# A change to a kernel

A Trainium2 kernel in raw Bass. Each change is traced through the code before it is run; then its result is given, and at the end why.

## The inputs

From the reference program:

~~~python
D_MODEL = 1024
BATCH = 1
SEQ = 512
DEPTH = 4
N_MIXERS = 3
N_A = (DEPTH + 2) // 3
N_B = (DEPTH + 1) // 3
N_C = DEPTH // 3
NORM_EPS = 1e-5
RWKV_HEAD = 64
RWKV_HEADS = D_MODEL // RWKV_HEAD
LORA_W = 64
LORA_A = 64
LORA_V = 32
LORA_G = 128
GN_EPS = 64e-5
CONV_WIDTH = 31
CONV_CH = D_MODEL
MLA_HEADS = 16
QK_NOPE = 64
QK_ROPE = 32
V_DIM = 64
Q_LORA = 384
KV_LORA = 256
ROPE_THETA = 10000.0
Q_BLOCK = 128
D_FF = 4 * D_MODEL
kernel_name = "hybrid_rwkv7_conformer_mla_trunk"
~~~

The reference program's inputs, by name, type and shape:

~~~text
x: float32 [1, 512, 1024]
positions: int32 [1, 512]
norm_mix: float32 [4, 1024]
norm_ffn: float32 [4, 1024]
norm_final: float32 [1024]
rw_mu: float32 [2, 6, 1024]
rw_wr: float32 [2, 1024, 1024]
rw_wk: float32 [2, 1024, 1024]
rw_wv: float32 [2, 1024, 1024]
rw_wo: float32 [2, 1024, 1024]
rw_w0: float32 [2, 1024]
rw_w1: float32 [2, 1024, 64]
rw_w2: float32 [2, 64, 1024]
rw_a0: float32 [2, 1024]
rw_a1: float32 [2, 1024, 64]
rw_a2: float32 [2, 64, 1024]
rw_g1: float32 [2, 1024, 128]
rw_g2: float32 [2, 128, 1024]
rw_kk: float32 [2, 1024]
rw_ka: float32 [2, 1024]
rw_rk: float32 [2, 16, 64]
rw_lnx_w: float32 [2, 1024]
rw_lnx_b: float32 [2, 1024]
rw_v0: float32 [1, 1024]
rw_v1: float32 [1, 1024, 32]
rw_v2: float32 [1, 32, 1024]
cv_w1: float32 [1, 1024, 2048]
cv_b1: float32 [1, 2048]
cv_dw: float32 [1, 31, 1024]
cv_bdw: float32 [1, 1024]
cv_ln_w: float32 [1, 1024]
cv_ln_b: float32 [1, 1024]
cv_w2: float32 [1, 1024, 1024]
cv_b2: float32 [1, 1024]
ml_wd: float32 [1, 1024, 672]
ml_gq: float32 [1, 384]
ml_wuq: float32 [1, 384, 1536]
ml_gkv: float32 [1, 256]
ml_wukv: float32 [1, 256, 2048]
ml_wo: float32 [1, 1024, 1024]
ff_w1: float32 [4, 1024, 4096]
ff_w2: float32 [4, 4096, 1024]
~~~

## The kernel

This version passes the check below. Parts that the changes do not touch are left out, as marked.

~~~python
from contextlib import ExitStack
import numpy as np
# ... lines 3 to 8 stand in the diff
AX_X = mybir.AxisListType.X
P = 128
SEQ, DM, DEPTH = 512, 1024, 4
NT = DM // P
HEAD = 64
CH = 64
NCH = SEQ // CH
LORA_W, LORA_A, LORA_V, LORA_G = 64, 64, 32, 128
TAPS = 31
PAD = TAPS - 1
D_FF = 4 * DM
FT = D_FF // P
HEADS, NOPE, ROPE, VDIM = 16, 64, 32, 64
QK = NOPE + ROPE
Q_LORA, KV_LORA = 384, 256
NORM_EPS, GN_EPS = 1e-5, 64e-5
# ... lines 25 to 30 stand in the diff
VECTORS = [
    [("rw_mu", 96), ("norm_mix", 32)],
    [("norm_ffn", 32), ("norm_final", 8), ("rw_w0", 16), ("rw_a0", 16), ("rw_kk", 16), ("rw_ka", 16),
     ("rw_rk", 16), ("rw_v0", 8)],
    [("rw_lnx_w", 16), ("rw_lnx_b", 16), ("cv_b1", 16), ("cv_bdw", 8), ("cv_ln_w", 8), ("cv_ln_b", 8),
     ("cv_b2", 8), ("ml_gq", 3), ("ml_gkv", 2)],
]
VEC_ROW = {}
for _g, _names in enumerate(VECTORS):
    _r = 0
# ... lines 41 to 45 left out
for _n, _w in [("ident", P), ("ones", P), ("pair", P), ("mask_g", P), ("mask_d", CH), ("mask_dt", CH),
               ("mask_et", CH), ("eye2", CH), ("cols", 8)]:
# ... lines 48 to 50 left out
def constants():
# ... lines 52 to 70 left out
    cols = np.zeros((P, 8))
# ... lines 72 to 74 left out
    cols[NOPE:NOPE + ROPE, 2] = np.tile(freq, 2)
# ... lines 76 to 80 left out
class Steps:
    def __init__(self, sem, known):
        self.sem, self.known, self.new = sem, known, {}
        self.count, self.loop_base, self.reg, self.per, self.stage = 0, None, None, 0, ""
    def mark(self, name):
        self.count += 1
        key = (self.stage, name)
        assert key not in self.new, key
        self.new[key] = (self.count, self.loop_base)
        return self.sem, 1
    def start_loop(self, reg):
        self.loop_base, self.reg = self.count, reg
    def end_loop(self, n):
        per = self.count - self.loop_base
        self.new[("per", self.loop_base)] = (per, None)
        self.count += per * (n - 1)
        self.loop_base = self.reg = None
    def at(self, name, i=None, stage=None):
# ... lines 99 to 104 left out
        return i * self.known[("per", base)][0] + value
    def __call__(self, name, i=None, stage=None):
        return self.sem, self.at(name, i, stage)
class Ring:
    def __init__(self, buf, landed):
        self.buf, self.landed = buf, landed
        self.loads = self.uses = 0
    def slot(self, s):
        return self.buf[:, s % SLOTS, :]
    def load(self, sp, view, src, last_use):
        if last_use:
# ... lines 116 to 121 stand in the diff
    with ctx:
        def sb(name, shape, dt=F32):
# ... lines 124 to 129 stand in the diff
        small = sb("small", [P, 1536])
        vec = sb("vec", [P, 3 * P])
        cst = sb("cst", [P, CONST_W])
        psum = ctx.enter_context(nc.psum_tensor("psum", [P, 8, 512], F32))
        def region(k):
            return arena[:, k, :].rearrange("p (t s) -> p t s", s=SEQ)
        def const(name, rows=P):
            at, w = CONSTS[name]
            return cst[0:rows, at:at + w]
        def col(name, j):
            g, r, _ = VEC_ROW[name]
# ... lines 141 to 146 stand in the diff
        act_s = Steps(sem("act_steps"), known.get("act", {}))
        dve_s = Steps(sem("dve_steps"), known.get("dve", {}))
        pool_s = Steps(sem("pool_steps"), known.get("pool", {}))
        everyone = {"pe": pe_s, "act": act_s, "dve": dve_s, "pool": pool_s}
        landed = [sem(f"weights_landed{s}") for s in range(SLOTS)]
        ring = Ring(ring_buf, landed)
        in_landed = sem("inputs_landed")
# ... lines 154 to 159 stand in the diff
        passed_pe, passed_pool = sem("passed_pe"), sem("passed_pool")
        class Banks:
            def __init__(self, jobs):
                self.names = [n for n, _ in jobs]
                self.who = dict(jobs)
            def bank(self, name):
                return psum[:, self.names.index(name) % 8, :]
            def free(self, name):
                k = self.names.index(name) - 8
                if k < 0:
                    return None
                before = self.names[k]
                return (act_s if self.who[before] == "act" else dve_s)("ev " + before)
# ... lines 173 to 175 left out
        def norm_act(act, tag, src, sq, scale=1.0 / DM, tiles=NT):
            for t in range(tiles):
                act.activation(sq[:, t, :], src[:, t, :], ACT.Square).then_inc(*act_s.mark(f"{tag} sq{t}"))
            act.wait_ge(*pe_s(f"{tag} sum"))
            act.activation(rstd, psum[:, 7, :], ACT.Sqrt, bias=eps, scale=scale).then_inc(*act_s.mark(f"{tag} root"))
        def norm_pe(pe, tag, sq, tiles=NT):
            for t in range(tiles):
                pe.wait_ge(*act_s(f"{tag} sq{t}"))
                mm = pe.matmul(psum[:, 7, :], const("ones"), sq[:, t, :], start=(t == 0), stop=(t == tiles - 1))
            mm.then_inc(*pe_s.mark(f"{tag} sum"))
        def norm_dve(dve, tag, src, dst, gain, tiles=NT):
            dve.wait_ge(*act_s(f"{tag} root"))
            dve.reciprocal(rstd, rstd).then_inc(*dve_s.mark(f"{tag} rstd"))
            dve.wait_ge(*dve_s(f"{tag} rstd"))
            for t in range(tiles):
                dve.scalar_tensor_tensor(dst[:, t, :], src[:, t, :], gain(t), rstd, ALU.mult,
# ... lines 192 to 197 stand in the diff
            wv = w.rearrange("(k p) n -> p k n", p=P)
            for s in range(SLOTS):
                ring.load(sp, cols_slot(s), wv[:, :, s * 256:(s + 1) * 256], last_use(s))
        def ffn_head(sp, layer, last_use):
            load_proj(sp, a["ff_w1"][layer][:, 0:SLOTS * 256], last_use)
# ... lines 203 to 223 stand in the diff
            for s in range(SLOTS):
                slot_landed(pe, s)
                for n in range(2):
                    job = f"{tag}{2 * s + n}"
                    if banks.free(job):
                        pe.wait_ge(*banks.free(job))
                    for k in range(NT):
                        if s == 0 and n == 0:
                            pe.wait_ge(*ready(k))
                        mm = pe.matmul(banks.bank(job), cols_slot(s)[:, k, n * P:(n + 1) * P], x[:, k, :],
                                       start=(k == 0), stop=(k == NT - 1))
                    mm.then_inc(*pe_s.mark(job))
            ring.uses += SLOTS
        def begin():
            stage("begin")
            x_in = arena[:, 2, :].rearrange("p (t d) -> p t d", d=DM)
            rows = arena[:, 3, 0:3 * P].rearrange("p (g c) -> p g c", c=P)
            with nc.Block() as block:
# ... lines 242 to 253 left out
                def _(pool):
                    pool.memset(lora[:], 0.0).then_inc(*pool_s.mark("clear"))
                @block.tensor
                def _(pe):
# ... lines 258 to 262 left out
                    for t in range(NT):
                        if t == 7:
                            pe.wait_ge(*act_s("vectors"))
                        for q in range(SEQ // P):
                            mm = pe.transpose(psum[:, t, q * P:(q + 1) * P], x_in[:, q, t * P:(t + 1) * P], const("ident"))
                        mm.then_inc(*pe_s.mark(f"x{t}"))
                @block.scalar
                def _(act):
                    act.wait_ge(*pe_s("vectors"))
                    for g, names in enumerate(VECTORS):
                        r = sum(k for _, k in names)
                        op = act.activation(vec[:, g * P:g * P + r], psum[:, 7, g * P:g * P + r], ACT.Copy)
                    op.then_inc(*act_s.mark("vectors"))
                    for t in range(0, NT, 2):
                        act.wait_ge(*pe_s(f"x{t}"))
                        act.activation(h[:, t, :], psum[:, t, :], ACT.Copy).then_inc(*act_s.mark(f"ev x{t}"))
                @block.vector
                def _(dve):
# ... lines 281 to 352 stand in the diff
            out_sb = arena[:, 2, :].rearrange("p (t d) -> p t d", d=DM)
            with nc.Block() as block:
                @block.tensor
                def _(pe):
                    norm_pe(pe, "n", sq)
                    for q in range(SEQ // P):
                        for half in range(2):
                            j = 2 * q + half
                            if j == 7:
                                pe.wait_ge(*act_s("n root"))
                            for t in range(4):
                                pe.wait_ge(*dve_s(f"n out{4 * half + t}"))
                                mm = pe.transpose(psum[:, j, t * P:(t + 1) * P],
                                                  u[:, 4 * half + t, q * P:(q + 1) * P], const("ident"))
                            mm.then_inc(*pe_s.mark(f"y{j}"))
                @block.scalar
                def _(act):
                    norm_act(act, "n", h, sq)
                    for j in range(0, 8, 2):
                        act.wait_ge(*pe_s(f"y{j}"))
                        act.activation(out_sb[:, j // 2, 0:512], psum[:, j, :], ACT.Copy).then_inc(*act_s.mark(f"y{j}"))
                @block.vector
                def _(dve):
                    norm_dve(dve, "n", h, u, lambda t: col("norm_final", t))
                    for j in range(1, 8, 2):
                        dve.wait_ge(*pe_s(f"y{j}"))
                        dve.tensor_copy(out_sb[:, j // 2, 512:1024], psum[:, j, :]).then_inc(*dve_s.mark(f"y{j}"))
                @block.sync
                def _(sp):
                    for q in range(SEQ // P):
                        sp.wait_ge(*act_s(f"y{2 * q}"))
                        sp.wait_ge(*dve_s(f"y{2 * q + 1}"))
                        sp.dma_start(a["out"][0, q * P:(q + 1) * P, :], out_sb[:, q, :]).then_inc(out_landed, 16)
                    sp.wait_ge(out_landed, 16 * (SEQ // P))
# ... lines 387 to 395 left out
        def rwkv_project(layer, m):
# ... lines 397 to 400 left out
            order = ["r", "k", "v", "w", "a", "g"]
# ... lines 402 to 408 left out
            w2, a2 = lora[0:LORA_W, 2048:3072], lora[0:LORA_A, 3072:4096]
# ... lines 410 to 416 left out
            with nc.Block() as block:
                @block.sync
                def _(sp):
# ... lines 420 to 435 left out
                    if not second:
                        sp.wait_ge(*act_s(f"ev v{NT - 1}"))
                        sp.dma_start(a["v_first"].rearrange("p (t s) -> p t s", s=SEQ), v).then_inc(v_stored, 16)
# ... lines 439 to 441 left out
                def _(pe):
# ... lines 443 to 469 left out
                    for t in range(NT):
                        pe.wait_ge(*banks.free(f"kk{t}"))
                        pe.wait_ge(*act_s(f"kk sq{t}"))
# ... lines 473 to 475 left out
                def _(act):
                    norm_act(act, "n", h, mixed[1])
                    def out(job, dst, func=ACT.Copy, **kw):
                        act.wait_ge(*pe_s(job))
                        act.activation(dst, banks.bank(job)[0:dst.shape[0]], func, **kw).then_inc(*act_s.mark(f"ev {job}"))
# ... lines 481 to 504 left out
                    for t in range(NT):
                        act.activation(kkn[:, t, :], k[:, t, :], ACT.Copy,
                                       scale=col("rw_kk", m * NT + t)).then_inc(*act_s.mark(f"kk{t}"))
# ... lines 508 to 581 left out
        def rwkv_scan(m):
# ... lines 583 to 636 left out
            def scalar_pass(act, i, new, old, prep, use):
# ... lines 638 to 640 left out
                if prep:
# ... lines 642 to 645 left out
                    act.activation(decay[:, :, 1:CH + 1], lw[:, :, new], ACT.Exp,
                                   scale=-DECAY).then_inc(*act_s.mark("decay"))
# ... lines 648 to 668 left out
            def vector_pass(dve, i, new, prep, use):
# ... lines 670 to 672 left out
                def turn(mark, dst, src):
# ... lines 674 to 734 left out
            def tensor_pass(pe, i, prep, use):
# ... lines 736 to 778 left out
                if use:
                    pe.wait_ge(*act_s("ev U1", i))
                    pe.sem_inc(passed_pe, 1)
                    for t in range(NT):
                        pe.matmul(b64(6)[:, t, :], state[:, t, :], ar[:, t, 2, :], start=True, stop=False,
                                  skip_group_check=True)
# ... lines 785 to 834 left out
            first, last = slice(0, CH), slice((NCH - 1) * CH, NCH * CH)
# ... lines 836 to 838 left out
                def _(pool):
                    for x, name in ((state, "state"), (uv, "uv"), (vst, "v")):
                        pool.memset(x[:], 0.0).then_inc(*pool_s.mark(f"zero {name}"))
                    pool.memset(decay[:, :, 0:1], 1.0).then_inc(*pool_s.mark("ones"))
                    pool.wait_ge(*pool_s("ones"))
                    gpsimd_pass(pool, None, first, True, False)
                @block.scalar
                def _(act):
                    act.wait_ge(*pool_s("ones"))
                    scalar_pass(act, None, first, None, True, False)
                @block.vector
                def _(dve):
                    vector_pass(dve, None, first, True, False)
                @block.tensor
                def _(pe):
                    tensor_pass(pe, None, True, False)
# ... lines 855 to 857 left out
                def _(pool):
                    with pool.Fori(0, NCH - 1) as i:
                        pool_s.start_loop(i)
                        gpsimd_pass(pool, i, bass.ds(i * CH + CH, CH), True, True)
                        pool_s.end_loop(NCH - 1)
                @block.scalar
                def _(act):
                    with act.Fori(0, NCH - 1) as i:
                        act_s.start_loop(i)
                        scalar_pass(act, i, bass.ds(i * CH + CH, CH), bass.ds(i * CH, CH), True, True)
                        act_s.end_loop(NCH - 1)
                @block.vector
                def _(dve):
                    with dve.Fori(0, NCH - 1) as i:
                        dve_s.start_loop(i)
                        vector_pass(dve, i, bass.ds(i * CH + CH, CH), True, True)
                        dve_s.end_loop(NCH - 1)
                @block.tensor
                def _(pe):
                    with pe.Fori(0, NCH - 1) as i:
                        pe_s.start_loop(i)
                        tensor_pass(pe, i, True, True)
                        pe_s.end_loop(NCH - 1)
# ... lines 881 to 883 left out
                def _(act):
                    scalar_pass(act, None, None, last, False, True)
                @block.vector
                def _(dve):
                    vector_pass(dve, None, None, False, True)
                @block.tensor
                def _(pe):
                    tensor_pass(pe, None, False, True)
        def rwkv_finish(layer, m):
            stage(f"finish{m}")
            y, bonus, gate, yc, sq, sd = region(5), region(6), region(2), region(7), region(3), region(4)
            banks = Banks([(f"mean{t}", "dve") for t in range(NT)] + [(f"var{t}", "act") for t in range(NT)]
                          + [(f"o{t}", "dve") for t in range(NT)])
            with nc.Block() as block:
                @block.sync
                def _(sp):
                    ffn_head(sp, layer, lambda s: pe_s(f"o{2 * s + 1}"))
# ... lines 901 to 912 left out
                def _(act):
                    for t in range(NT):
                        act.wait_ge(*dve_s(f"ev mean{t}"))
                        act.activation(sq[:, t, :], yc[:, t, :], ACT.Square).then_inc(*act_s.mark(f"sq{t}"))
                    for t in range(NT):
                        act.wait_ge(*pe_s(f"var{t}"))
                        act.activation(sd[:, t, :], banks.bank(f"var{t}"), ACT.Sqrt, bias=gn_eps,
                                       scale=1.0 / HEAD).then_inc(*act_s.mark(f"ev var{t}"))
# ... lines 921 to 940 left out
                def _(pool):
                    for t in range(NT):
                        pool.wait_ge(*dve_s(f"with bonus{t}"))
                        pool.tensor_tensor(y[:, t, :], yc[:, t, :], gate[:, t, :],
                                           ALU.mult).then_inc(*pool_s.mark(f"gated{t}"))
        def conv_glu(layer):
            stage("glu")
            sq = region(6)
            banks = Banks([(f"{x}{4 * turn + 2 * p + n}", "dve" if x == "a" else "act")
                           for turn in range(2) for p in range(2) for x in "ab" for n in range(2)])
            with nc.Block() as block:
                @block.sync
                def _(sp):
                    bring(sp, taps_rows, a["cv_dw"][0])
                    w1 = a["cv_w1"][0].rearrange("(k p) n -> p k n", p=P)
                    for s in range(SLOTS):
                        c = (2 + s // 2) * 256 + (s % 2) * DM
                        last = [f"a{1 + 2 * (s // 2)}", f"b{1 + 2 * (s // 2)}"][s % 2]
                        ring.load(sp, cols_slot(s), w1[:, :, c:c + 256], pe_s(last))
                    load_proj(sp, a["cv_w2"][0], lambda s: pe_s([f"a{5 + 2 * (s // 2)}", f"b{5 + 2 * (s // 2)}"][s % 2]))
                taps_in = ins["n"]
                @block.gpsimd
                def _(pool):
                    pool.memset(glu[:, :, 0:PAD], 0.0).then_inc(*pool_s.mark("pad"))
# ... lines 965 to 991 left out
                def _(act):
# ... lines 993 to 996 left out
                    for n in range(NT):
                        act.wait_ge(*pe_s(f"b{n}"))
                        act.activation(sig[:, n, :], banks.bank(f"b{n}"), ACT.Sigmoid,
                                       bias=col("cv_b1", NT + n)).then_inc(*act_s.mark(f"ev b{n}"))
                @block.vector
                def _(dve):
                    norm_dve(dve, "n", h, u, lambda t: col("norm_mix", layer * NT + t))
                    for n in range(NT):
                        dve.wait_ge(*pe_s(f"a{n}"))
                        dve.wait_ge(*act_s(f"ev b{n}"))
                        dve.scalar_tensor_tensor(glu[:, n, PAD:PAD + SEQ], banks.bank(f"a{n}"), col("cv_b1", n),
                                                 sig[:, n, :], ALU.add, ALU.mult).then_inc(*dve_s.mark(f"ev a{n}"))
        def conv_taps():
# ... lines 1010 to 1014 left out
            with nc.Block() as block:
                @block.vector
                def _(dve):
                    for t in range(NT):
# ... lines 1019 to 1021 left out
                        dve.tensor_tensor(diag[:, b, 0:PE_TAPS, :], eye,
                                          taps[:, t, 0:PE_TAPS].unsqueeze(2).broadcast_to([P, PE_TAPS, P]),
                                          ALU.mult).then_inc(*dve_s.mark(f"diag{t}"))
                        for j in range(PE_TAPS + ACT_TAPS, TAPS):
                            first = j == PE_TAPS + ACT_TAPS
# ... lines 1027 to 1035 left out
                        dve.scalar_tensor_tensor(acc[:, t, :], psum[:, t, :], col("cv_bdw", t), acc[:, t, :],
                                                 ALU.add, ALU.add).then_inc(*dve_s.mark(f"taps{t}"))
                        dve.wait_ge(*dve_s(f"taps{t}"))
                        dve.wait_ge(*pool_s(f"term{t} {ACT_TAPS - 1}"))
                        dve.tensor_tensor(z[:, t, :], acc[:, t, :], acc2[:, t, :],
                                          ALU.add).then_inc(*dve_s.mark(f"z{t}"))
                @block.scalar
                def _(act):
                    for t in range(NT):
                        for j in range(ACT_TAPS):
                            n = t * ACT_TAPS + j
                            if n >= 8:
                                before = n - 8
                                act.wait_ge(*pool_s(f"term{before // ACT_TAPS} {before % ACT_TAPS}"))
                            tap = PE_TAPS + j
                            act.activation(term[:, n % 8, :], glu[:, t, tap:tap + SEQ], ACT.Copy,
                                           scale=taps[:, t, tap:tap + 1]).then_inc(*act_s.mark(f"term{t} {j}"))
                @block.gpsimd
                def _(pool):
                    for t in range(NT):
                        for j in range(ACT_TAPS):
# ... lines 1057 to 1060 left out
                            else:
                                pool.wait_ge(*pool_s(f"term{t} {j - 1}"))
                                op = pool.tensor_tensor(acc2[:, t, :], acc2[:, t, :], term[:, n % 8, :], ALU.add)
                            op.then_inc(*pool_s.mark(f"term{t} {j}"))
                @block.tensor
                def _(pe):
                    for t in range(NT):
                        pe.wait_ge(*dve_s(f"diag{t}"))
                        for j in range(PE_TAPS):
                            mm = pe.matmul(psum[:, t, :], diag[:, t % 2, j, :], glu[:, t, j:j + SEQ],
                                           start=(j == 0), stop=(j == PE_TAPS - 1))
                        mm.then_inc(*pe_s.mark(f"conv{t}"))
        def conv_finish(layer):
            stage("convout")
            z, zc, sq = region(4), region(5), region(6)
            banks = Banks([(f"o{t}", "dve") for t in range(NT)])
            with nc.Block() as block:
                @block.sync
                def _(sp):
                    ffn_head(sp, layer, lambda s: pe_s(f"o{2 * s + 1}"))
                @block.tensor
                def _(pe):
                    for t in range(NT):
                        mm = pe.matmul(psum[:, 6, :], const("ones"), z[:, t, :], start=(t == 0), stop=(t == NT - 1))
                    mm.then_inc(*pe_s.mark("mean"))
                    norm_pe(pe, "n", sq)
                    proj_pe(pe, "o", banks, z, lambda k: act_s(f"silu{k}"))
                @block.scalar
                def _(act):
                    for t in range(NT):
                        act.wait_ge(*dve_s(f"centred{t}"))
                        act.activation(sq[:, t, :], zc[:, t, :], ACT.Square).then_inc(*act_s.mark(f"n sq{t}"))
                    act.wait_ge(*pe_s("n sum"))
                    act.activation(rstd, psum[:, 7, :], ACT.Sqrt, bias=eps, scale=1.0 / DM).then_inc(*act_s.mark("n root"))
                    for t in range(NT):
                        act.wait_ge(*dve_s(f"n out{t}"))
                        act.activation(z[:, t, :], zc[:, t, :], ACT.Silu,
                                       bias=col("cv_ln_b", t)).then_inc(*act_s.mark(f"silu{t}"))
                @block.vector
                def _(dve):
                    dve.wait_ge(*pe_s("mean"))
                    for t in range(NT):
                        dve.scalar_tensor_tensor(zc[:, t, :], psum[:, 6, :], -1.0 / DM, z[:, t, :],
                                                 ALU.mult, ALU.add).then_inc(*dve_s.mark(f"centred{t}"))
                    norm_dve(dve, "n", zc, zc, lambda t: col("cv_ln_w", t))
                    for t in range(NT):
                        dve.wait_ge(*pe_s(f"o{t}"))
                        dve.scalar_tensor_tensor(h[:, t, :], banks.bank(f"o{t}"), col("cv_b2", t), h[:, t, :],
                                                 ALU.add, ALU.add).then_inc(*dve_s.mark(f"ev o{t}"))
# ... lines 1110 to 1123 left out
        Q_HEADS = [6, 6, 4]
        wd_slot = lambda s, w: ring.slot(s)[:, 0:NT * w].rearrange("p (k n) -> p k n", n=w)
        uq_slot = lambda s, w: ring.slot(s)[:, 0:CQ * w].rearrange("p (k n) -> p k n", n=w)
        def mla_down(layer):
            stage("down")
            sq = region(3)
# ... lines 1130 to 1133 left out
            angle = lora[NOPE:QK, 2560:3072]
            freq = cst[NOPE:QK, CONSTS["cols"][0] + 2:CONSTS["cols"][0] + 3]
            rstd_kv = low[0]
            with nc.Block() as block:
                @block.sync
                def _(sp):
                    bring(sp, pos_i, a["positions"][0].partition_broadcast(ROPE))
                    bring(sp, lora[:, 0:P + ROPE], a["extras"][:, 0:P + ROPE])
                    wuq = a["ml_wuq"][0].rearrange("(k p) n -> p k n", p=P)
                    wukv = a["ml_wukv"][0].rearrange("(k p) n -> p k n", p=P)
                    c = 0
                    for j, nh in enumerate(Q_HEADS):
                        ring.load(sp, uq_slot(3 + j, nh * QK), wuq[:, :, c:c + nh * QK],
                                  pe_s(["", "c1", "c3"][j]) if j else ffn_last_use(layer - 1)(3))
                        c += nh * QK
                    ring.load(sp, rows_slot(2), wukv[:, :, 0:DM], pe_s("c5"))
                loads_all = ins["n"]
                @block.tensor
                def _(pe):
                    norm_pe(pe, "n", sq)
                    for s, tiles in enumerate(([0, 1], [2, 3], [4, 5])):
                        slot_landed(pe, s)
                        w = wd_slot(s, 256 if s < 2 else P + ROPE)
                        for n, t in enumerate(tiles):
                            rows = slice(NOPE, QK) if t == 5 else slice(0, P)
                            for k in range(NT):
# ... lines 1160 to 1164 left out
                    ring.uses += 3
                    for t in range(CQ + CKV):
# ... lines 1167 to 1169 left out
                        if t == CQ - 1:
                            mm.then_inc(*pe_s.mark("cq sum"))
                    mm.then_inc(*pe_s.mark("ckv sum"))
                @block.scalar
                def _(act):
                    norm_act(act, "n", h, sq)
                    for t in range(6):
                        rows = slice(NOPE, QK) if t == 5 else slice(0, P)
                        act.wait_ge(*pe_s(f"c{t}"))
                        act.activation(cbuf[rows, t, :], banks.bank(f"c{t}")[rows], ACT.Copy).then_inc(*act_s.mark(f"ev c{t}"))
                    for t in range(CQ + CKV):
                        act.wait_ge(*act_s(f"ev c{t}"))
                        act.activation(sq[:, t, :], cbuf[:, t, :], ACT.Square).then_inc(*act_s.mark(f"csq{t}"))
                    act.wait_ge(*pe_s("cq sum"))
                    act.wait_ge(*dve_s(f"n out{NT - 1}"))
                    act.activation(rstd, psum[:, 6, :], ACT.Sqrt, bias=eps, scale=1.0 / Q_LORA).then_inc(*act_s.mark("cq root"))
                    act.wait_ge(*pe_s("ckv sum"))
                    act.activation(rstd_kv, psum[:, 7, :], ACT.Sqrt, bias=eps,
                                   scale=1.0 / KV_LORA).then_inc(*act_s.mark("ckv root"))
# ... lines 1189 to 1193 left out
                def _(dve):
# ... lines 1195 to 1219 left out
                    for name, buf, ts, gain in (("cq", rstd, range(CQ), "ml_gq"), ("ckv", rstd_kv, range(CQ, CQ + CKV), "ml_gkv")):
                        dve.wait_ge(*act_s(f"{name} root"))
                        dve.reciprocal(buf, buf).then_inc(*dve_s.mark(f"{name} rstd"))
                        dve.wait_ge(*dve_s(f"{name} rstd"))
                        for t in ts:
                            dve.scalar_tensor_tensor(cbuf[:, t, :], cbuf[:, t, :], col(gain, t - ts[0]), buf,
                                                     ALU.mult, ALU.mult).then_inc(*dve_s.mark(f"latent{t}"))
        def mla_up(layer):
# ... lines 1228 to 1235 left out
            with nc.Block() as block:
                @block.sync
                def _(sp):
                    wukv = a["ml_wukv"][0].rearrange("(k p) n -> p k n", p=P)
                    ring.load(sp, rows_slot(3), wukv[:, :, DM:2 * DM], pe_s(f"q{Q_HEADS[0] - 1}"))
                    wv = a["ml_wo"][0].rearrange("(k p) n -> p k n", p=P)
                    last = [f"q{Q_HEADS[0] + Q_HEADS[1] - 1}", f"q{HEADS - 1}", "v6", "v7"]
                    for s in range(SLOTS):
                        ring.load(sp, cols_slot(s), wv[:, :, s * 256:(s + 1) * 256], pe_s(last[s]))
# ... lines 1245 to 1325 left out
        def mla_attend(layer):
            stage("attend")
            scale = 1.0 / float(np.sqrt(QK))
# ... lines 1329 to 1333 left out
            top, ntop, total, inv = (small[:, 8 * j:8 * j + 8] for j in range(4))
            with nc.Block() as block:
# ... lines 1336 to 1413 left out
                def _(act):
                    with act.Fori(0, HEADS // 2) as i:
                        act_s.start_loop(i)
                        for b in range(2):
                            for qi in range(NQ):
# ... lines 1419 to 1421 left out
                                act.activation(probs[:, j, 0:(qi + 1) * P], psum[:, qi, 0:(qi + 1) * P], ACT.Exp,
                                               bias=ntop[:, j:j + 1], scale=scale,
# ... lines 1424 to 1438 left out
                def _(sp):
                    ffn_head(sp, layer, lambda s: pe_s(f"o{2 * s + 1}"))
                @block.tensor
                def _(pe):
                    proj_pe(pe, "o", banks, o_t, lambda k: act_s("O", HEADS // 2 - 1, "attend"))
                @block.vector
                def _(dve):
                    for t in range(NT):
                        dve.wait_ge(*pe_s(f"o{t}"))
                        dve.tensor_tensor(h[:, t, :], h[:, t, :], banks.bank(f"o{t}"),
                                          ALU.add).then_inc(*dve_s.mark(f"ev o{t}"))
# ... lines 1450 to 1461 left out
        last = lambda layer: ffn_last_use(layer)
# ... lines 1463 to 1506 left out
~~~

## The check

Each version is built for the chip and then run in the instruction-level simulator with its race detector on. The run must end, and the outputs must be finite and agree with the reference within bounds. A version can fail by a data race, a semaphore race, a deadlock, NaN or inf, wrong values, a read of memory that it has not written, or a refusal by the build. The simulator fills memory that was never written with NaN and refuses most reads of bytes that still belong to an earlier tile.

## Change 1, to the kernel above

~~~diff
--- before.py
+++ after.py
@@ -3,6 +3,7 @@
 import concourse.bass as bass
 from concourse import mybir
 F32 = mybir.dt.float32
+F32R = mybir.dt.float32r
 I32 = mybir.dt.int32
 ALU = mybir.AluOpType
 ACT = mybir.ActivationFunctionType
@@ -25,6 +26,7 @@
 DECAY = float(np.exp(-0.5))
 TWO_PI = 2.0 * np.pi
 PI_BELOW = float(np.nextafter(np.float32(np.pi), np.float32(0)))
+TURNS = D_FF // DM
 PE_TAPS, ACT_TAPS = 13, 6
 SLOTS = 4
 SLOT = 2048
@@ -116,6 +118,26 @@
             sp.wait_ge(*last_use)
         sp.dma_start(view, src).then_inc(self.landed[self.loads % SLOTS], 16)
         self.loads += 1
+class Split:
+    def __init__(self, hi, lo, hi_made, lo_made, ring):
+        self.bufs, self.hi_made, self.lo_made, self.ring = (hi, lo), hi_made, lo_made, ring
+        self.done = 0
+    def make_hi(self, act, g, i=0, per=0):
+        r = self.ring
+        act.wait_ge(r.landed[(r.uses + g) % SLOTS], 16 * (i * (per // SLOTS) + (r.uses + g) // SLOTS + 1))
+        act.activation(self.bufs[0][:, g % 2, :], r.slot(r.uses + g), ACT.Copy).then_inc(self.hi_made, 1)
+    def make_lo(self, dve, g, i=0, per=0):
+        dve.wait_ge(self.hi_made, i * per + (self.done + g + 1))
+        hi, lo = (b[:, g % 2, :] for b in self.bufs)
+        dve.tensor_tensor(lo, self.ring.slot(self.ring.uses + g), hi.bitcast(F32),
+                          ALU.subtract).then_inc(self.lo_made, 1)
+    def made(self, g, i=0, per=0):
+        return self.lo_made, i * per + (self.done + g + 1)
+    def three(self, pe, out, g, view, cols, x, start, stop):
+        (wh, wl), (xh, xl) = (view(b[:, g % 2, :])[cols] for b in self.bufs), x
+        pe.matmul(out, wh, xh, start=start, stop=False, skip_group_check=True)
+        pe.matmul(out, wh, xl, start=False, stop=False, skip_group_check=True)
+        return pe.matmul(out, wl, xh, start=False, stop=stop, skip_group_check=True)
 def build(nc, a, known):
     ctx = ExitStack()
     new = {}
@@ -124,6 +146,7 @@
             return ctx.enter_context(nc.sbuf_tensor(name, shape, dt))
         def sem(name):
             return ctx.enter_context(nc.semaphore(name))
+        arena_at = -(-nc.sbuf_base // 32) * 32
         arena = sb("arena", [P, 10, NT * SEQ])
         ring_buf = sb("ring", [P, SLOTS, SLOT])
         lora = sb("lora", [P, 5120])
@@ -141,6 +164,12 @@
             return vec[:, g * P + r + j:g * P + r + j + 1]
         eps = cst[:, CONSTS["cols"][0]:CONSTS["cols"][0] + 1]
         gn_eps = cst[:, CONSTS["cols"][0] + 1:CONSTS["cols"][0] + 2]
+        def placed(name, k, shape):
+            return nc.alloc_sbuf_tensor_at(name, shape, F32R, offset=arena_at + k * NT * SEQ * 4)
+        def tiles_at_slots(name, k):
+            return placed(name, k, [P, 2, SLOT])[:]
+        def tiles_at(name, k):
+            return placed(name, k, [P, NT, SEQ])[:]
         rstd = small[:, 0:512]
         low = [small[:, 512:1024], small[:, 1024:1536]]
         pe_s = Steps(sem("pe_steps"), known.get("pe", {}))
@@ -154,6 +183,7 @@
         out_landed = sem("outputs_landed")
         ins = {"n": 0}
         h, u = region(0), region(1)
+        split = Split(tiles_at_slots("w_hi", 5), tiles_at_slots("w_lo", 6), sem("weights_hi"), sem("weights_lo"), ring)
         def stage(name):
             for s in everyone.values():
                 s.stage = name
@@ -192,6 +222,10 @@
                                          ALU.mult).then_inc(*dve_s.mark(f"{tag} out{t}"))
         def cols_slot(s):
             return ring.slot(s).rearrange("p (k n) -> p k n", n=256)
+        def by_cols(x):
+            return x.rearrange("p (k n) -> p k n", n=256)
+        def by_rows(x):
+            return x.rearrange("p (k n) -> p k n", n=DM)
         def rows_slot(s):
             return ring.slot(s).rearrange("p (k n) -> p k n", n=DM)
         def load_proj(sp, w, last_use):
@@ -203,21 +237,18 @@
         def ffn_body(sp, layer):
             w1 = a["ff_w1"][layer].rearrange("(k p) n -> p k n", p=P)
             w2 = a["ff_w2"][layer].rearrange("(c k p) n -> p c k n", p=P, k=2)
-            turns = D_FF // 256 // SLOTS
-            with sp.Fori(0, turns - 1) as i:
+            with sp.Fori(0, TURNS - 1) as i:
+                for s in range(SLOTS):
+                    ring.load(sp, rows_slot(s), w2[:, i * SLOTS + s, :, :], split.made(s, i, 2 * SLOTS))
                 for s in range(SLOTS):
                     ring.load(sp, cols_slot(s), w1[:, :, bass.ds((i * SLOTS + (SLOTS + s)) * 256, 256)],
-                              pe_s(f"up{2 * s + 1}", i))
-            for t in range(2):
-                for s in range(SLOTS):
-                    ring.load(sp, rows_slot(s), w2[:, t * SLOTS + s, :, :],
-                              pe_s(f"down{s} first") if t else pe_s(f"up{2 * s + 1}", turns - 1))
-            with sp.Fori(0, turns - 2) as i:
-                for s in range(SLOTS):
-                    ring.load(sp, rows_slot(s), w2[:, i * SLOTS + (2 * SLOTS + s), :, :], pe_s(f"down{s}", i))
-            ring.loads += SLOTS * (2 * turns - 1) - 4 * SLOTS
+                              split.made(SLOTS + s, i, 2 * SLOTS))
+            for s in range(SLOTS):
+                ring.load(sp, rows_slot(s), w2[:, (TURNS - 1) * SLOTS + s, :, :],
+                          split.made(2 * SLOTS * (TURNS - 1) + s))
+            ring.loads += 2 * SLOTS * (TURNS - 2)
         def ffn_last_use(layer):
-            return lambda s: pe_s(f"down{s}", D_FF // 256 // SLOTS - 2, f"ffn{layer}")
+            return lambda s: split.made(2 * SLOTS * (TURNS - 1) + SLOTS + s)
         def slot_landed(pe, s, i=0):
             pe.wait_ge(landed[(ring.uses + s) % SLOTS], 16 * (i + (ring.uses + s) // SLOTS + 1))
         def proj_pe(pe, tag, banks, x, ready):
@@ -281,72 +312,157 @@
                     for t in range(1, NT, 2):
                         dve.wait_ge(*pe_s(f"x{t}"))
                         dve.tensor_copy(h[:, t, :], psum[:, t, :]).then_inc(*dve_s.mark(f"ev x{t}"))
+        x_parts = (tiles_at("x_hi", 1), tiles_at("x_lo", 2))
+        hid_parts = (tiles_at("hid_hi", 3), tiles_at("hid_lo", 4))
         def ffn(layer, next_loads):
             stage(f"ffn{layer}")
-            hid = arena[:, 2:6, :].rearrange("p a (t s) -> p (a t) s", s=SEQ)
-            sq = region(6)
-            turns = FT // 8
-            use0 = ring.uses
+            sq, total, scaled, square = region(9), region(8)[:, 0, :], region(8)[:, 2:4, :], region(7)
+            per = 2 * SLOTS
+            (xh, xl), (hh, hl) = x_parts, hid_parts
+            gain = lambda t: col("norm_ffn", layer * NT + t)
+            part = lambda x, k: (x[0][:, k, :], x[1][:, k, :])
             with nc.Block() as block:
                 @block.sync
                 def _(sp):
                     ffn_body(sp, layer)
                     next_loads(sp)
+                @block.gpsimd
+                def _(pool):
+                    for t in range(1, NT):
+                        pool.wait_ge(*act_s(f"sq{t}"))
+                        if t > 1:
+                            pool.wait_ge(*pool_s(f"total{t - 1}"))
+                        pool.tensor_tensor(total, sq[:, 0, :] if t == 1 else total, sq[:, t, :],
+                                           ALU.add).then_inc(*pool_s.mark(f"total{t}"))
                 @block.tensor
                 def _(pe):
-                    norm_pe(pe, "n", sq)
-                    pe.wait_ge(*dve_s(f"n out{NT - 1}"))
-                    with pe.Fori(0, turns) as i:
+                    def up(pre, g0, i, now):
+                        for s in range(SLOTS):
+                            pe.wait_ge(*split.made(g0 + s, i, per))
+                            order = [(n, k) for n in range(2) for k in range(NT)]
+                            if pre and s == 0:
+                                order = [(n, k) for k in range(NT) for n in range(2)]
+                            for n, k in order:
+                                b = 2 * s + n
+                                if pre and s == 0 and n == 0:
+                                    pe.wait_ge(*dve_s(f"x{k}"))
+                                if pre and b == 7 and k == 0:
+                                    pe.wait_ge(*act_s("root"))
+                                if not pre and k == 0:
+                                    pe.wait_ge(*dve_s(f"add{b}", now))
+                                mm = split.three(pe, psum[:, b, :], g0 + s, by_cols,
+                                                 np.s_[:, k, n * P:(n + 1) * P], part(x_parts, k), k == 0, k == NT - 1)
+                                if k == NT - 1:
+                                    mm.then_inc(*pe_s.mark(f"{pre}up{b}"))
+                            if pre and s == 0:
+                                pe.wait_ge(*pool_s(f"total{NT - 1}"))
+                                pe.matmul(psum[:, 7, :], const("ones"), total, start=True,
+                                          stop=True).then_inc(*pe_s.mark("sum"))
+                    def down(pre, g0, i, before):
+                        for s in range(SLOTS):
+                            pe.wait_ge(*split.made(g0 + s, i, per))
+                            for k in range(2):
+                                pe.wait_ge(*dve_s(f"hid{2 * s + k}", before))
+                                for n in range(NT):
+                                    if s == 0 and k == 0:
+                                        pe.wait_ge(*dve_s(f"scaled{n}", before))
+                                    last = s == SLOTS - 1 and k == 1
+                                    mm = split.three(pe, psum[:, n, :], g0 + s, by_rows,
+                                                     np.s_[:, k, n * P:(n + 1) * P], part(hid_parts, 2 * s + k),
+                                                     s == 0 and k == 0, last)
+                                    if last:
+                                        mm.then_inc(*pe_s.mark(f"{pre}out{n}"))
+                            if s < SLOTS - 1:
+                                mm.then_inc(*pe_s.mark(f"{pre}down{s}"))
+                    up("first ", 0, 0, None)
+                    with pe.Fori(0, TURNS - 1) as i:
                         pe_s.start_loop(i)
-                        for s in range(SLOTS):
-                            slot_landed(pe, s, i)
-                            for n in range(2):
-                                b = 2 * s + n
-                                pe.wait_ge(*act_s(f"relu{b}", i - 1))
-                                for k in range(NT):
-                                    mm = pe.matmul(psum[:, b, :], cols_slot(s)[:, k, n * P:(n + 1) * P], u[:, k, :],
-                                                   start=(k == 0), stop=(k == NT - 1))
-                                mm.then_inc(*pe_s.mark(f"up{b}"))
-                        pe_s.end_loop(turns)
-                    ring.uses += turns * SLOTS
-                    pe.wait_ge(*dve_s("square7", turns - 1))
-                    def down(turn, i, first):
-                        for s in range(SLOTS):
-                            slot_landed(pe, s, turn)
-                            for k in range(2):
-                                for n in range(NT):
-                                    mm = pe.matmul(psum[:, n, :], rows_slot(s)[:, k, n * P:(n + 1) * P],
-                                                   hid[:, turn * 8 + (2 * s + k), :], start=(first and s == 0 and k == 0),
-                                                   stop=False, skip_group_check=True)
-                            mm.then_inc(*pe_s.mark(f"down{s}" + first * " first"))
-                    down(0, None, True)
-                    with pe.Fori(0, turns - 1) as i:
-                        pe_s.start_loop(i)
-                        down(i + 1, i, False)
-                        pe_s.end_loop(turns - 1)
-                    ring.uses += turns * SLOTS
+                        down("", SLOTS, i, i - 1)
+                        up("", per, i, i)
+                        pe_s.end_loop(TURNS - 1)
+                    down("last ", SLOTS + per * (TURNS - 1), 0, TURNS - 2)
                 @block.scalar
                 def _(act):
-                    norm_act(act, "n", h, sq)
-                    with act.Fori(0, turns) as i:
+                    def up(pre, g0, i, now):
+                        for s in range(SLOTS):
+                            if not (pre and s == 1):
+                                if s == 0 and not pre:
+                                    act.wait_ge(*pe_s("out7", now))
+                                elif s:
+                                    act.wait_ge(*pe_s(f"{pre}up{2 * s - 1}", now))
+                                split.make_hi(act, g0 + s + 1, i, per)
+                            if pre and s == 0:
+                                act.wait_ge(*pe_s(f"{pre}up1"))
+                                split.make_hi(act, g0 + 2)
+                                act.wait_ge(*pe_s("sum"))
+                                act.activation(rstd, psum[:, 7, :], ACT.Sqrt, bias=eps,
+                                               scale=1.0 / DM).then_inc(*act_s.mark("root"))
+                            for b in (2 * s, 2 * s + 1):
+                                act.wait_ge(*dve_s(f"{pre}square{b}", now))
+                                act.activation(hh[:, b, :], square[:, b, :],
+                                               ACT.Copy).then_inc(*act_s.mark(f"{pre}hid{b}"))
+                    def down(pre, g0, i, before):
+                        for s in range(SLOTS - (pre == "last ")):
+                            act.wait_ge(*(pe_s(f"{pre}down{s - 1}", None if pre else i) if s else pe_s("up7", before)))
+                            split.make_hi(act, g0 + s + 1, i, per)
+                    split.make_hi(act, 0)
+                    for t in range(NT):
+                        act.activation(xh[:, t, :], h[:, t, :], ACT.Copy, scale=gain(t)).then_inc(*act_s.mark(f"x{t}"))
+                        act.activation(sq[:, t, :], h[:, t, :], ACT.Square).then_inc(*act_s.mark(f"sq{t}"))
+                    up("first ", 0, 0, None)
+                    with act.Fori(0, TURNS - 1) as i:
                         act_s.start_loop(i)
-                        for b in range(8):
-                            act.wait_ge(*pe_s(f"up{b}", i))
-                            act.activation(hid[:, i * 8 + b, :], psum[:, b, :], ACT.Relu).then_inc(*act_s.mark(f"relu{b}"))
-                        act_s.end_loop(turns)
+                        down("", SLOTS, i, i - 1)
+                        up("", per, i, i)
+                        act_s.end_loop(TURNS - 1)
+                    down("last ", SLOTS + per * (TURNS - 1), 0, TURNS - 2)
                 @block.vector
                 def _(dve):
-                    norm_dve(dve, "n", h, u, lambda t: col("norm_ffn", layer * NT + t))
-                    with dve.Fori(0, turns) as i:
+                    def rest(pre, b, now):
+                        dve.wait_ge(*act_s(f"{pre}hid{b}", now))
+                        dve.tensor_tensor(hl[:, b, :], square[:, b, :], hh[:, b, :].bitcast(F32),
+                                          ALU.subtract).then_inc(*dve_s.mark(f"{pre}hid{b}"))
+                    def up(pre, g0, i, now):
+                        for s in range(SLOTS):
+                            if not (pre and s == 1):
+                                split.make_lo(dve, g0 + s + 1, i, per)
+                            if pre and s == 0:
+                                split.make_lo(dve, g0 + 2)
+                                dve.wait_ge(*act_s("root"))
+                                dve.reciprocal(rstd, rstd).then_inc(*dve_s.mark("rstd"))
+                                dve.wait_ge(*dve_s("rstd"))
+                            for b in (2 * s, 2 * s + 1):
+                                dve.wait_ge(*pe_s(f"{pre}up{b}", now))
+                                dve.tensor_tensor(scaled[:, b % 2, :], psum[:, b, :], rstd,
+                                                  ALU.mult).then_inc(*dve_s.mark(f"{pre}scaled{b}"))
+                                dve.wait_ge(*dve_s(f"{pre}scaled{b}", now))
+                                dve.scalar_tensor_tensor(square[:, b, :], scaled[:, b % 2, :], 0.0, scaled[:, b % 2, :],
+                                                         ALU.max, ALU.mult).then_inc(*dve_s.mark(f"{pre}square{b}"))
+                                if b:
+                                    rest(pre, b - 1, now)
+                        rest(pre, 7, now)
+                    def down(pre, g0, i, now):
+                        for s in range(SLOTS - (pre == "last ")):
+                            split.make_lo(dve, g0 + s + 1, i, per)
+                        for n in range(NT):
+                            dve.wait_ge(*pe_s(f"{pre}out{n}", now))
+                            dve.tensor_tensor(h[:, n, :], h[:, n, :], psum[:, n, :],
+                                              ALU.add).then_inc(*dve_s.mark(f"{pre}add{n}"))
+                    for t in range(NT):
+                        dve.wait_ge(*act_s(f"x{t}"))
+                        dve.scalar_tensor_tensor(xl[:, t, :], h[:, t, :], gain(t), xh[:, t, :].bitcast(F32),
+                                                 ALU.mult, ALU.subtract).then_inc(*dve_s.mark(f"x{t}"))
+                        if t == 0:
+                            split.make_lo(dve, 0)
+                    up("first ", 0, 0, None)
+                    with dve.Fori(0, TURNS - 1) as i:
                         dve_s.start_loop(i)
-                        for b in range(8):
-                            dve.wait_ge(*act_s(f"relu{b}", i))
-                            dve.tensor_tensor(hid[:, i * 8 + b, :], hid[:, i * 8 + b, :], hid[:, i * 8 + b, :],
-                                              ALU.mult).then_inc(*dve_s.mark(f"square{b}"))
-                        dve_s.end_loop(turns)
-                    dve.wait_ge(*pe_s(f"down{SLOTS - 1}", turns - 2))
-                    for n in range(NT):
-                        dve.tensor_tensor(h[:, n, :], h[:, n, :], psum[:, n, :], ALU.add).then_inc(*dve_s.mark(f"add{n}"))
+                        down("", SLOTS, i, i)
+                        up("", per, i, i)
+                        dve_s.end_loop(TURNS - 1)
+                    down("last ", SLOTS + per * (TURNS - 1), 0, None)
+            ring.uses += per * TURNS
+            split.done += per * TURNS
         def end():
             stage("end")
             sq = region(6)
~~~

### Trace

**Step 1. Inventory, in diff order.**
- `F32R` dtype and `TURNS = 4096 // 1024 = 4` are added.
- `Split` adds w_hi and w_lo halves (`g % 2`), semaphores `hi_made` and `lo_made`, a Python counter `done`, and a three-matmul product.
- `arena_at`, `placed`, `tiles_at_slots` and `tiles_at` place F32R tensors over arena regions.
- `split` puts w_hi on region 5 and w_lo on region 6.
- `by_cols` and `by_rows` are views of a slot.
- `ffn_body` now interleaves w2 and w1 loads, each waiting on `split.made`.
- `ffn_last_use` now returns `split.made(...)` and ignores `layer`.
- `ffn` is rewritten. x parts use regions 1 and 2, hid parts 3 and 4, square 7, total and scaled 8, sq 9. PSUM banks 0..7 are used. `ring.uses` and `split.done` grow by 32 at the end.

**Step 2. Placement.** One region is 8*512*4 = 16384 bytes. `[P, 2, 2048]` fp32 is 16384 bytes, and so is `[P, 8, 512]`. Regions 1 to 9 carry distinct roles and h keeps region 0. No new SBUF is reserved if the placed tensors only alias the arena. How `alloc_sbuf_tensor_at` treats an overlap is not printed.

**Step 3. Group numbers.** Up turn t uses groups 8t..8t+3, and down turn t uses 8t+4..8t+7, so the last group is 31. `make_hi` calls run 0; 1,2,3,4 in the first up; 5..8 and 9..12 at i=0; 21..24 and 25..28 at i=2; then 29,30,31. That is 32, matching `split.done += per * TURNS`. `make_lo` makes the same list.

**Step 4. Can a w_hi half be overwritten while PE reads it?** Group 2 takes group 0's half after `first up1`, which is the last product of slot 0 in the k-outer order. Group 3 waits `first up3` and group 4 waits `first up5`. In the loop, group 5 waits `up7`, group 8 waits `down2` (group 6), and group 9 waits `out7` (group 7). TensorE matmuls complete in program order, so each wait covers the full use. The lo half follows hi, and PE waits on lo. Closed by those waits.

**Step 5. Negative trip counts.** At i=0, `pe_s("up7", i - 1)` must name `first up7`. PE marks before the loop are up0, up1, sum, up2..up7 = 9. Per trip: down0..2, out0..7, up0..7 = 19. Value 9+19-19 = 9, which is right. DVE before the loop has 8 x, 1 rstd and 24 others = 33. Per trip it has 8 adds and 24 = 32. Position p gives 33+8+p-32 = 9+p, equal to the first turn's 8+1+p. The counts agree, assuming the partly omitted `at` computes base plus i*per.

**Step 6. PSUM banks.** The rms sum goes to bank 7 after `total7`. The first `up7` waits `root`, so ScalarE has finished. In down, PE's waits on VectorE name `hid{2s+k}` and `scaled{n}`, so bank n is overwritten only after VectorE read it. The next up waits `add{b}` before `start=True`. No two engines meet in a bank.

**Step 7. VectorE reuse.** Scaled half b%2 is rewritten at b+2. Before that, `rest(pre, b)` waits `hid{b}` from ScalarE, which waited `square{b}`, the reader of that half. `total` steps wait on their predecessor. hh and hl of the next turn are written only after a later `up{b}`, which PE issues after all down products. These close.

**Step 8. Arithmetic.** The gain is applied to x and rstd multiplies per token after the up product. `max(s, 0) * s` is relu squared. hi*hi, hi*lo and lo*hi keep near-fp32 accuracy. Three products start once, at k=0 or at s=0,k=0.

**Step 9. Ring loads inside ffn.** The head has already loaded groups 0..3. At i=0, w2 loads wait for lo counts 1..4, and w1 loads wait for 5..8. At i=2 the w1 loads wait for 21..24. The last w2 loads wait for 25..28. Loads are counted as 8+16+4 = 28 plus 4 from the head = 32, equal to `ring.uses += per * TURNS`. The landed target `16 * (2i + (uses+g)//4 + 1)` advances by 32 per trip for two loads per slot. This agrees.

**Step 10. Who calls `ffn_last_use`, and when?** Inside `ffn`, `next_loads(sp)` runs while `split.done` still holds the value before this layer, if the omitted lambdas call `last` there. `split.made(24 + 4 + s)` then gives old done + 29 + s, correct for group 28+s.

There is another printed call, in `mla_down`: `pe_s(["", "c1", "c3"][j]) if j else ffn_last_use(layer - 1)(3))`. Formerly it resolved through the stage name `ffn{layer}`, which does not depend on when it is asked. Now `made` is evaluated with the current `done`, after ffn ran `split.done += per * TURNS`.

**Step 11. Numbers at that call.** With DEPTH 4, one conv layer and one MLA layer, the sizes `N_A=2, N_B=1, N_C=1` put rwkv at 0 and 3, conv at 1, MLA at 2. After ffn0 done is 32, and after ffn1 it is 64. The call gives 64 + (8*3 + 4 + 3) + 1 = 96. The `lo_made` semaphore is incremented only in `make_lo`, called only in `ffn`. After ffn1 it stands at 64. It cannot pass 64 before ffn2, which follows the MLA layer.

**Step 12. Is the wait really executed?** `Ring.load` does `if last_use: sp.wait_ge(*last_use)`, and the tuple is non-empty. The sync queue therefore stops at the j=0 load of `wuq`. Everything after it on that queue never issues: the later `wuq` loads, the `wukv` load, and the MLA output-projection and ffn2 head loads. PE's use of these slots in `mla_up` is partly left out, but ffn2's first `make_hi` needs landed weights that this same queue must issue. So `lo_made` cannot grow to 96. Even with another layer order, the target is always 32 above all increments made so far, and the next ffn depends on the stalled queue.

**Step 13. Weighing.** The ffn interior traces clean through waits and counts, so ffn0 and ffn1 should run to their ends. The certain fault comes in the third layer: a wait for 96 on a semaphore that stops at 64. It holds on every schedule. A build refusal over the aliased F32R placement is the remaining alternative, with no printed line pointing to it. The forecast is a hang in `mla_down`.

Verdict before the run: it deadlocks (chance of passing: 4 in 100).

### Result

The version deadlocked.

~~~text
DeadlockException: Deadlock detected!
simulate(): machine quiescent with 5 timeline(s) still parked — deadlock:
  Core 0: DVE waits for PL, PL waits for SP, SP waits for DVE.
  The program has branches, so an instruction said to be still to come may never run.
  Core 0: DVE is stuck at I-6852 (EventSemaphore, just before kernel.py:1430): barrier_Pool_Activation_PE_DVE_SP_release (Sem97) is 0 and must be >= 1. PL I-6857 (EventSemaphore, just before kernel.py:1416) would add 4, but comes 1 instruction after I-6856, where PL is stuck; 11 more instructions would add to it.
  Core 0: PL is stuck at I-6856 (EventSemaphore, just before kernel.py:1416): barrier_Pool_Activation_PE_DVE_SP_gather (Sem96) is 3 and must be >= 4. SP I-6853 (Drain, just before kernel.py:119) would add 1, but comes 5 instructions after I-6649, where SP is stuck; 44 more instructions would add to it.
  Core 0: SP is stuck at I-6649 (DMACopy, kernel.py:119): weights_lo (Sem111) is 64 and must be >= 96. DVE I-9149 (TensorTensor, kernel.py:132) would add 1, but comes 172 instructions after I-6852, where DVE is stuck; 31 more instructions would add to it.
  Core 0: ACT is stuck at I-6848 (EventSemaphore, just before kernel.py:1409): barrier_Pool_Activation_PE_DVE_SP_release (Sem97) is 0 and must be >= 1. PL I-6857 (EventSemaphore, just before kernel.py:1416) would add 4, but comes 1 instruction after I-6856, where PL is stuck; 11 more instructions would add to it.
  ... the rest is left out
~~~

## Trying a fix

Steps 10 to 12 found this fault. SP is stuck at `kernel.py:119` with `weights_lo` at 64, needing 96, because `ffn_last_use` reads the advanced `split.done`. The target must depend on `layer` instead: 64 for slot 3 after ffn1. Mending the helper covers every caller.

~~~diff
--- before.py
+++ after.py
@@ -249,5 +249,5 @@
             ring.loads += 2 * SLOTS * (TURNS - 2)
         def ffn_last_use(layer):
-            return lambda s: split.made(2 * SLOTS * (TURNS - 1) + SLOTS + s)
+            return lambda s: (split.lo_made, 2 * SLOTS * TURNS * (layer + 1) - SLOTS + s + 1)
         def slot_landed(pe, s, i=0):
             pe.wait_ge(landed[(ring.uses + s) % SLOTS], 16 * (i + (ring.uses + s) // SLOTS + 1))
~~~

Layer l now gives 32 * (l + 1) - 3 + s, which equals the old value inside that layer's ffn and stays right after it. The call in `mla_down` asks for 64, already reached, so the queue moves on. This rests on one ffn per layer, numbered from 0 in order. The remaining risk is a fault in the MLA stages or the later ffn runs that the stall hid; the first two ffn runs already completed. Chance of passing: 88 in 100.

The patched version passed the check.

The run confirms that the target taken from `layer` ends the stall, and that the later stages hid no second fault that the check finds; the patched version was not run on a chip. It cures the fault: the wait names the last split of the slot, as intended. It gives up no overlap and no part of the change. It rests on one ffn per layer, numbered in order from 0, in lines left out. The wait at j = 0 in `mla_down` is another place to mend.

## Why change 1 failed

A wait needs increments that can occur before it; the rule comes from the code and the message. Before the change, `ffn_last_use` named the stage (`f"ffn{layer}"`), so its target was the same wherever it was asked. A chip would hang too (not run), since the Trainium skill's "Debugging Trainium Hangs" lists unsatisfiable semaphore waits as a cause of hangs.

The trace in hindsight. The forecast of a deadlock was right, and steps 10 to 12 decided it. Step 12 closes the cycle through ffn2's `make_hi`; the message shows a nearer closure, at a block barrier that SP never reaches, so DVE cannot go on to the missing increments. Step 11 took the layer order from the reference constants, because the kernel's own calls of the layers are left out; the counts in the message confirm that two ffn layers run before the MLA layer. Step 5 rested on the partly omitted `at`, and step 10 on omitted lambdas. The results settle the doubts of steps 2 and 13: the build accepted the placed tensors, and ffn0 and ffn1 made all their increments. The pass of the patched version bears out the counts inside `ffn` for the later layers as well.

To carry over. When a wait target stops being looked up by stage name and starts using a running build-time counter, find every caller of the helper and recompute the target with the counter's value at that call, especially callers placed after the counter has advanced.
